# A change to a kernel

A Trainium2 kernel in Tile. Each change is traced through the code before it is run; then its result is given, and at the end why.

## The inputs

From the reference program:

~~~python
D_MODEL = 1024
BATCH = 1
SEQ = 1024
DEPTH = 1
DEC_BATCH = 1
DEC_SEQ = 32
PAST_LEN = 512
CHUNK = 64
D_MIX = 2 * D_MODEL
D_A = D_MIX // 4
D_B = D_MIX // 2
D_C = D_MIX // 4
CONV_A_W = 3
SSM_HEAD_DIM = 64
SSM_HEADS = D_B // SSM_HEAD_DIM
SSM_GROUPS = 2
SSM_STATE = 128
CONV_B_W = 4
D_XBC = D_B + 2 * SSM_GROUPS * SSM_STATE
SSD_CHUNK = CHUNK
CONV_C_W = 31
D_FF = ((8 * D_MODEL // 3 + 127) // 128) * 128
CONV_F_W = 3
D_IN = 3 * D_A + D_B + D_XBC + SSM_HEADS + 2 * D_C
EPS = 1e-5
kernel_name = 'hybrid_stream_encoder_step'
_first_inputs = setup_inputs
_narrow_inputs = setup_inputs
~~~

The reference program's inputs, by name, type and shape:

~~~text
x_prompt: float32 [1, 1024, 1024]
x_sample: float32 [1, 32, 1024]
state_conv_a: float32 [1, 1, 2, 512]
state_ssm: float32 [1, 1, 16, 64, 128]
state_conv_b: float32 [1, 1, 3, 1536]
state_conv_c: float32 [1, 1, 30, 512]
state_conv_ffn: float32 [1, 1, 2, 2816]
norm_mix_g: float32 [1, 1024]
w_in: float32 [1, 1024, 5136]
conv_a_w: float32 [1, 3, 512]
conv_b_w: float32 [1, 4, 1536]
conv_b_bias: float32 [1, 1536]
dt_bias: float32 [1, 16]
a_log: float32 [1, 16]
d_skip: float32 [1, 16]
ssm_norm_g: float32 [1, 1024]
conv_c_w: float32 [1, 31, 512]
conv_c_bias: float32 [1, 512]
ln_c_g: float32 [1, 512]
ln_c_b: float32 [1, 512]
w_out: float32 [1, 2048, 1024]
norm_ffn_g: float32 [1, 1024]
w_up: float32 [1, 1024, 5632]
conv_ffn_w: float32 [1, 3, 2816]
w_down: float32 [1, 2816, 1024]
final_norm_g: float32 [1024]
~~~

## The kernel

This version passes the check below. Parts that the changes do not touch are left out, as marked.

~~~python
from collections import deque
from contextlib import ExitStack
import concourse.bass as bass
import concourse.tile as tile
from concourse import mybir
from concourse.masks import make_identity
F32 = mybir.dt.float32
F32R = mybir.dt.float32r
ALU = mybir.AluOpType
AF = mybir.ActivationFunctionType
PSUM = bass.MemoryType.PSUM
DRAM = bass.MemoryType.DRAM
P = 128
D = 1024
# ... lines 15 to 25 stand in the diff
        self.credit = 0.0
    def add(self, gen, front=False):
        (self.tasks.appendleft if front else self.tasks.append)(gen)
    def pump(self, amount):
        self.credit = min(self.credit + amount, amount + 1.0)
        while self.tasks and self.credit > 0:
# ... lines 32 to 37 stand in the diff
        for _ in gen:
            pass
        if gen in self.tasks:
            self.tasks.remove(gen)
    def drain(self):
        while self.tasks:
            if next(self.tasks[0], None) is None:
                self.tasks.popleft()
# ... lines 46 to 56 left out
):
    nc = tc.nc
    v, act, pe, pool = nc.vector, nc.scalar, nc.tensor, nc.gpsimd
    ctx = ExitStack()
    with ctx:
        const = ctx.enter_context(tc.tile_pool(name="const", bufs=1))
# ... lines 63 to 73 stand in the diff
        ones = const.tile([P, P], F32, name="ones")
        v.memset(ones, 1.0)
        tri = const.tile([P, P], F32, name="tri")
        pool.affine_select(out=tri, in_=ones, compare_op=ALU.is_ge, fill=0.0, base=0,
# ... lines 78 to 84 stand in the diff
            return w[0, r0:r0 + D, c:c + P].rearrange("(k p) m -> p k m", p=P)
        units = []
        for f in range(4):
            units.append(("c_gate", f, [cols(w_in, 0, COL_G + 512 + f * P)]))
# ... lines 89 to 94 left out
        XBC = [8, 10, 0, 1, 2, 3, 9, 11, 4, 5, 6, 7]
# ... lines 96 to 119 left out
        index = {(kind, i): n for n, (kind, i, _) in enumerate(units)}
        raw, parts = {}, {}
        def load(n):
            if n >= len(units) or n in raw or n in parts:
                return
            kind, i, srcs = units[n]
            r = slot(1024, name=f"raw{n}")
            if kind == "dt":
                dma(out=r[:, 0:128].rearrange("p (k m) -> p k m", m=16),
                    in_=w_in[0, :, COL_DT:COL_DT + 16].rearrange("(k p) m -> p k m", p=P))
            else:
                dst = r.rearrange("p (k m) -> p k m", m=P)
                step = 8 // len(srcs)
                for j, s in enumerate(srcs):
                    dma(out=dst[:, j * step:(j + 1) * step, :], in_=s)
            raw[n] = r
# ... lines 136 to 155 left out
        def weights(n, ahead=1):
# ... lines 157 to 164 left out
        bg = Background()
        deferred = []
        ticks = []
# ... lines 168 to 174 left out
        psum = ExitStack()
        gps = psum.enter_context(tc.tile_pool(name="gps", bufs=3, space=PSUM))
        ops = psum.enter_context(tc.tile_pool(name="ops", bufs=1, space=PSUM))
        def bank(tag):
# ... lines 179 to 201 stand in the diff
            else:
# ... lines 203 to 209 stand in the diff
        def gapped(buf, k, c0, w):
            return [(o, n, (2 * k + t if s else k + t)) for o, t, n, s in split_tokens(c0, w)]
        def run_pieces(k):
            return [(0, 0, NP), (NP, NP + k, NS)]
        def conv_steps(out, buf, k, w_of, bias=None):
            L = NP + k + NS
            if bias is None:
                v.tensor_scalar(out=out[:, 0:L], in0=buf[:, 0:L], scalar1=w_of(0), scalar2=None,
                                op0=ALU.mult)
            else:
                v.tensor_scalar(out=out[:, 0:L], in0=buf[:, 0:L], scalar1=w_of(0), scalar2=bias,
                                op0=ALU.mult, op1=ALU.add)
            yield 0.7
            for j in range(1, k + 1):
                v.scalar_tensor_tensor(out=out[:, 0:L], in0=buf[:, j:j + L], scalar=w_of(j),
                                       in1=out[:, 0:L], op0=ALU.mult, op1=ALU.add)
                yield 1.35
        def pcol(c):
            return par[:, c:c + 1]
        def token_rows(t):
            return (x_prompt[0, t * P:(t + 1) * P, :], P) if t < 8 else (x_sample[0], NS)
        xt = []
        def load_x(t):
            src, n = token_rows(t)
            x = slot(1024, name=f"x{t}")
# ... lines 235 to 242 stand in the diff
             ("b_c", conv_c_bias[0].rearrange("(f p) -> f p", p=P), 4)],
            [("st_c", state_conv_c[0, 0].rearrange("k (f p) -> (k f) p", p=P), 120),
             ("g_ln", ln_c_g[0].rearrange("(f p) -> f p", p=P), 4),
             ("b_ln", ln_c_b[0].rearrange("(f p) -> f p", p=P), 4)],
            [("w_b", conv_b_w[0].rearrange("k (f p) -> (k f) p", p=P), 48),
# ... lines 248 to 250 left out
             ("st_a", state_conv_a[0, 0].rearrange("k (f p) -> (k f) p", p=P), 8),
# ... lines 252 to 328 stand in the diff
            pool.tensor_copy(buf[:, k + NP:2 * k + NP], st)
        def take_state(pack, buf, k, f):
            pool.tensor_copy(pack[:, 0, :, f], buf[:, NP:NP + k])
            pool.tensor_copy(pack[:, 1, :, f], buf[:, NP + k + NS:NP + 2 * k + NS])
        def give_state(pack, k, F, outs, tag):
            for j, dst in enumerate(outs):
# ... lines 335 to 337 left out
                act.activation(s[0:k * F, 0:P], b[0:k * F, 0:P], AF.Copy)
                dma(out=dst[0, 0].rearrange("k (f p) -> (k f) p", p=P), in_=s[0:k * F, 0:P])
        scope = ExitStack()
# ... lines 341 to 365 stand in the diff
            vt = slot(T, name="vt")
# ... lines 367 to 370 left out
            def e_v(j, c0, w, ps, vt=vt):
                act.activation(vt[:, c0:c0 + w], ps[:, 0:w], AF.Copy)
            def e_c(j, c0, w, ps, vt=vt, buf=buf, uc=uc, f=f):
# ... lines 374 to 379 left out
            def e_b(j, c0, w, ps, uc=uc, ya=ya, f=f):
                for o, t, n, s in split_tokens(c0, w):
                    u = t + 2 if s else t
                    v.tensor_tensor(out=ya[:, t:t + n], in0=ps[:, o:o + n], in1=uc[:, u:u + n],
# ... lines 384 to 399 stand in the diff
        etot = const.tile([P, 144], F32, name="etot")
        acd = dram.tile([16, T], F32, name="acd")
        ecd = dram.tile([16, T], F32, name="ecd")
        def dt_steps():
            wk = slot(1024, name="dtwork")
# ... lines 405 to 416 stand in the diff
            v.tensor_tensor(out=x[0:NS, 128:144], in0=b[0:NS, 128:144], in1=dtb[0:NS, :], op=ALU.add)
            v.scalar_tensor_tensor(out=e, in0=x, scalar=-1.0, in1=x, op0=ALU.mult, op1=ALU.max)
            act.activation(e, e, AF.Exp, scale=-1.0)
            yield 1.0
# ... lines 421 to 435 left out
            v.tensor_copy(dtv[0:NS, 128:144], x[0:NS, 128:144])
            dap = slot(288, name="dap")
            d3 = dap.rearrange("p (t h) -> p t h", h=32)
            v.memset(dap, 0.0)
# ... lines 440 to 446 stand in the diff
            pe.matmul(bd[:, 1], ones, d3[:, :, 0:16], start=True, stop=True)
            v.tensor_scalar(out=nacum, in0=b[:, 0:144], scalar1=-1.0, scalar2=None, op0=ALU.mult)
# ... lines 449 to 455 stand in the diff
                b = bank(tag)
                ts = range(4 * j, min(4 * j + 4, 9))
                o = 0
                for t in ts:
# ... lines 460 to 467 left out
        dt_task = dt_steps()
        bg.add(dt_task, front=True)
        xbc = {}
# ... lines 471 to 480 left out
        b_tasks = {}
        def xbc_unit(i):
            buf = slot(T + 6, name=f"bb{i}")
            put_state(buf, 3, "st_b", i, 12)
# ... lines 485 to 491 stand in the diff
        yc = []
        def layer_norm():
            a = cacc
# ... lines 495 to 539 left out
        y2 = [(g, c) for g in range(2) for c in range(9)]
        ssd = {"phase": 0, "j": 0}
        live = {}
        spool = []
        def chunk_cols(c):
            return (c * P, P) if c < 8 else (NP, NS)
        def s_fetch(j):
            if j >= len(y2):
                return
            g, c = y2[j]
            c0, q = chunk_cols(c)
            e = slot(1024, name="E")
            e3 = e[:, 0:8 * q].rearrange("p (h q) -> p h q", q=q)
            dma(out=e3[0:q], in_=acd[8 * g:8 * g + 8, c0:c0 + q].partition_broadcast(q))
            pool.affine_select(out=e3[0:q], in_=e3[0:q], compare_op=ALU.is_ge, fill=-1e30, base=0,
# ... lines 555 to 561 stand in the diff
                        in_=src[half].partition_broadcast(64))
            live[j] = {"e": e3, "ea": ea}
        state = {}
        def s_a(j):
            g, c = y2[j]
            c0, q = chunk_cols(c)
            xT = bank("xT")
            mb = bank("misc")
            for i in range(4):
                pe.transpose(xT[0:q, i * P:(i + 1) * P], xbc[4 * g + i][:, c0:c0 + q], ident)
            pe.transpose(mb[0:q, 0:P], xbc[8 + g][:, c0:c0 + q], ident)
            pe.matmul(mb[0:q, P:P + q], xbc[8 + g][:, c0:c0 + q], xbc[10 + g][:, c0:c0 + q],
                      start=True, stop=True)
            live[j].update(xT=xT, mb=mb)
        def s_b(j):
            g, c = y2[j]
            c0, q = chunk_cols(c)
            d = live[j]
            h0 = 16 * c + 8 * g
            xd = spool[0].tile([P, 512], F32, tag="xd", bufs=2, name="xd")
            v.tensor_tensor(out=xd[0:q].rearrange("p (h e) -> p h e", e=64),
                            in0=d["xT"][0:q].rearrange("p (h e) -> p h e", e=64),
                            in1=dtv[0:q, h0:h0 + 8].unsqueeze(2).to_broadcast([q, 8, 64]), op=ALU.mult)
            bt = spool[0].tile([P, P], F32, tag="bt", bufs=2, name="bt")
            act.activation(bt[0:q, :], d["mb"][0:q, 0:P], AF.Copy)
            xe = spool[0].tile([P, 512], F32, tag="xe", bufs=2, name="xe")
            pool.tensor_tensor(out=xe[0:q].rearrange("p (h e) -> p h e", e=64),
# ... lines 589 to 598 stand in the diff
            d = live[j]
            v.tensor_tensor(out=d["e"][0:q], in0=d["e"][0:q],
                            in1=d["mb"][0:q, P:P + q].unsqueeze(1).to_broadcast([q, 8, q]), op=ALU.mult)
        def s_d(j):
            g, c = y2[j]
# ... lines 604 to 609 stand in the diff
                for i in range(4):
                    pe.matmul(yo[:, i * q:(i + 1) * q], S[:, i * P:(i + 1) * P], cm, start=True, stop=True)
                d["yo"] = yo
            yd = bank("yd")
            for h in range(8):
# ... lines 615 to 623 stand in the diff
            d = live.pop(j)
            h0 = 16 * c + 8 * g
            if c == 0:
                S = state[g, False] = spool[0].tile([P, 512], F32, tag="S", bufs=2, name="S")
                v.tensor_copy(S, d["st"])
# ... lines 629 to 634 left out
                v.tensor_tensor(out=S, in0=S, in1=d["st"], op=ALU.add)
# ... lines 636 to 639 left out
                v.tensor_tensor(out=y[:, 0:4 * q], in0=d["yo"][:, 0:4 * q], in1=d["ea"][:, 0:4 * q],
                                op=ALU.mult)
                v.tensor_tensor(out=y[:, 0:4 * q], in0=y[:, 0:4 * q], in1=d["yd"][:, 0:4 * q], op=ALU.add)
            for i in range(4):
                t = 4 * g + i
                o = xbc[t][:, c0:c0 + q]
                v.scalar_tensor_tensor(out=o, in0=o, scalar=dskip[:, t:t + 1], in1=y[:, i * q:(i + 1) * q],
                                       op0=ALU.mult, op1=ALU.add)
            if c >= 7:
                give_ssm(g, c == 8)
# ... lines 650 to 656 stand in the diff
                pe.transpose(b[:, i * P:(i + 1) * P], si[:, i, :], ident)
            S = state[g, True] = spool[0].tile([P, 512], F32, tag="S", bufs=2, name="S")
            v.tensor_copy(S, b)
        def give_ssm(g, sample):
            S = state.pop((g, sample))
# ... lines 662 to 713 stand in the diff
                q = slot(T, name="ysq") if ssb else slot(T, name="ssb")
                act.activation(q, xbc[t], AF.Square)
                if ssb:
                    v.tensor_tensor(out=ssb[0], in0=ssb[0], in1=q, op=ALU.add)
                    yield 1.3
                else:
                    ssb.append(q)
        def split_y(t):
# ... lines 722 to 757 stand in the diff
                s = small("zs")
                act.activation(s[:, 0:w], ps[:, 0:w], AF.Copy)
                def put():
                    dma(out=zd[t][:, c0:c0 + w], in_=s[:, 0:w])
# ... lines 762 to 771 stand in the diff
                y = yc[k - 4]
            else:
# ... lines 774 to 818 stand in the diff
            split_y(t)
        rb = slot(T, name="rb")
        for c0, w in CH:
            rms_factor(rb, ssb[0], c0, w, "misc")
        ssb.clear()
        rpool = scope.enter_context(tc.tile_pool(name="res", bufs=1))
        res, fH, fL = [], [], []
        ss2 = slot(T, name="ss2")
        yH = [gH[t] for t in range(8)]
        yL = [gL[t] for t in range(8)]
        gH.clear()
        gL.clear()
        for m in range(8):
# ... lines 832 to 837 left out
            def e_o2(j, c0, w, ps, m=m, r=r, a=a, b=b):
                s = small("o2")
                gk = pcol(at["gf"] + m)
# ... lines 841 to 844 left out
                v.scalar_tensor_tensor(out=b[:, c0:c0 + w], in0=rc, scalar=gk,
                                       in1=a[:, c0:c0 + w].bitcast(F32), op0=ALU.mult, op1=ALU.subtract)
                if m == 0:
                    act.activation(ss2[:, c0:c0 + w], rc, AF.Square)
                else:
# ... lines 850 to 856 stand in the diff
            rms_factor(rf, ss2, c0, w, "misc")
# ... lines 858 to 864 stand in the diff
        def up_group(fs):
            for f in fs:
# ... lines 867 to 875 left out
                        for _ in conv_steps(ca, buf, 2, lambda i: pcol(at["w_f"] + NF * i + f)):
# ... lines 877 to 881 left out
                def e_u(j, c0, w, ps):
                    for o, t, n, s in split_tokens(c0, w):
                        u = t + 2 if s else t
                        v.tensor_tensor(out=p[:, t:t + n], in0=ps[:, o:o + n], in1=ca[:, u:u + n],
# ... lines 886 to 892 stand in the diff
                mid[f] = (a, b)
        def down_group(fs, last=False):
            n0 = index["down", fs[0]]
            ws = [weights(n0 + i, 1) for i in range(len(fs))]
# ... lines 897 to 903 stand in the diff
                o = ps[:, 0:w]
                for i, ((hi, lo), (a, b)) in enumerate(zip(ws, ms)):
# ... lines 906 to 910 left out
                v.tensor_tensor(out=rc, in0=rc, in1=o, op=ALU.add)
                if last and m == 7:
                    final(j)
# ... lines 914 to 939 stand in the diff
            if g == len(GROUPS) - 1:
# ... lines 941 to 943 left out
        dma(out=gb, in_=final_norm_g.partition_broadcast(P))
        gbc.append(gb)
# ... lines 946 to 952 stand in the diff
        'norm_ffn_g', 'w_up', 'conv_ffn_w', 'w_down', 'final_norm_g']
_STATES = [(1, 1, 2, 512), (1, 1, 16, 64, 128), (1, 1, 3, 1536), (1, 1, 30, 512), (1, 1, 2, 2816)]
_OUTS = [(1, 1024, 1024), (1, 32, 1024)] + _STATES + _STATES
def kernel(**inputs):
# ... lines 957 to 961 left out
    for name in _INS:
        a = _np.ascontiguousarray(inputs[name])
        arrays[f"in_{name}_dram"] = a
        args.append(nc.dram_tensor(f"in_{name}_dram", a.shape, mybir.dt.from_np(a.dtype), kind="ExternalInput").ap())
    for i, shape in enumerate(_OUTS):
        args.append(nc.dram_tensor(f"out_{i}_dram", shape, F32, kind="ExternalOutput").ap())
    with tile.TileContext(nc) as tc:
        hybrid_stream_encoder_step(tc, *args)
    r = _run(nc, [arrays], core_ids=[0])
    return tuple(r.results[0][f"out_{i}_dram"] for i in range(len(_OUTS)))
~~~

## The check

Each version is built for the chip and then run in the instruction-level simulator with its race detector on. The run must end, and the outputs must be finite and agree with the reference within bounds. A version can fail by a data race, a semaphore race, a deadlock, NaN or inf, wrong values, a read of memory that it has not written, or a refusal by the build. The simulator fills memory that was never written with NaN and refuses most reads of bytes that still belong to an earlier tile. Tile gives a tile its slot at its first write; tiles of one tag take their slots in the order in which the code first writes them, while other ready work may be reordered; a deadlock over slots is found when the kernel is built.

## Change 1, to the kernel above

~~~diff
--- before.py
+++ after.py
@@ -15,11 +15,13 @@
 NP = 1024
 NS = 32
 T = NP + NS
-CH = [(0, 384), (384, 384), (768, 288)]
+CH = [(0, 256), (256, 384), (640, 416)]
+TILES = [(0, 1), (2, 3, 4), (5, 6, 7, 8)]
 FF = 2816
 NF = FF // P
 EPS = 1e-5
 COL_V, COL_B, COL_C, COL_Z, COL_X, COL_DT, COL_G = 0, 512, 1024, 1536, 2560, 4096, 4112
+PAUSE = float('inf')
 class Background:
     def __init__(self):
         self.tasks = deque()
@@ -32,6 +34,8 @@
             cost = next(self.tasks[0], None)
             if cost is None:
                 self.tasks.popleft()
+            elif cost is PAUSE:
+                self.credit = 0.0
             else:
                 self.credit -= cost
     def finish(self, gen):
@@ -63,11 +67,12 @@
         dram = ctx.enter_context(tc.tile_pool(name="dram", bufs=1, space=DRAM))
         stage = ctx.enter_context(tc.tile_pool(name="stage", bufs=4))
         slots = ctx.enter_context(tc.tile_pool(name="slots", bufs=SLOTS))
-        ctx.enter_context(tc.manual_schedule())
+        if MANUAL:
+            ctx.enter_context(tc.manual_schedule())
         def slot(cols, dtype=F32, name="s"):
             return slots.tile([P, cols], dtype, tag="s", name=name)
         def small(name, bufs=4):
-            return stage.tile([P, 384], F32, tag="c", name=name)
+            return stage.tile([P, 416], F32, tag="c", name=name)
         dma = nc.sync.dma_start
         ident = const.tile([P, P], F32, name="ident")
         make_identity(nc, ident)
@@ -78,7 +83,7 @@
                            pattern=[[1, P]], channel_multiplier=-1)
         eps = const.tile([P, 1], F32, name="eps")
         v.memset(eps, EPS)
-        par = const.tile([P, 512], F32, name="par")
+        par = const.tile([P, 520], F32, name="par")
         sel = const.tile([P, 16], F32, name="sel")
         v.tensor_tensor(out=sel, in0=ident[:, 0:16], in1=ident[:, 32:48], op=ALU.add)
         def cols(w, r0, c):
@@ -179,23 +184,21 @@
             if tag == "g":
                 return gps.tile([P, 512], F32, tag="g", name="g")
             return ops.tile([P, 512], F32, tag=tag, name=tag)
-        def product(n, aH, aL, evac, amount, kouter=False, ahead=1):
+        def three(o, hi, lo, aH, aL, k, first, last, c0, w):
+            x, y = aH[k][:, c0:c0 + w], aL[k][:, c0:c0 + w]
+            pe.matmul(o, hi[:, k, :], x, start=first, stop=False)
+            if lo is None:
+                pe.matmul(o, hi[:, k, :], y, start=False, stop=last)
+                return
+            pe.matmul(o, hi[:, k, :], y, start=False, stop=False)
+            pe.matmul(o, lo[:, k, :], x, start=False, stop=last)
+        def product(n, aH, aL, evac, amount, kouter=False, ahead=1, K=tuple(range(8))):
             hi, lo = weights(n, ahead)
-            K = range(len(aH))
-            last = len(aH) - 1
-            def three(ps, k, c0, w):
-                o = ps[:, 0:w]
-                pe.matmul(o, hi[:, k, :], aH[k][:, c0:c0 + w], start=(k == 0), stop=False)
-                if lo is None:
-                    pe.matmul(o, hi[:, k, :], aL[k][:, c0:c0 + w], start=False, stop=(k == last))
-                    return
-                pe.matmul(o, hi[:, k, :], aL[k][:, c0:c0 + w], start=False, stop=False)
-                pe.matmul(o, lo[:, k, :], aH[k][:, c0:c0 + w], start=False, stop=(k == last))
             if kouter:
                 banks = [bank("g") for _ in CH]
                 for k in K:
                     for ps, (c0, w) in zip(banks, CH):
-                        three(ps, k, c0, w)
+                        three(ps[:, 0:w], hi, lo, aH, aL, k, k == K[0], k == K[-1], c0, w)
                 for j, (c0, w) in enumerate(CH):
                     evac(j, c0, w, banks[j])
                     tick(amount)
@@ -203,7 +206,7 @@
                 for j, (c0, w) in enumerate(CH):
                     ps = bank("g")
                     for k in K:
-                        three(ps, k, c0, w)
+                        three(ps[:, 0:w], hi, lo, aH, aL, k, k == K[0], k == K[-1], c0, w)
                     evac(j, c0, w, ps)
                     tick(amount)
             del parts[n]
@@ -235,8 +238,8 @@
             dma(out=x[0:n, :], in_=src)
             xt.append(x)
         ROWS = [
-            [("gm", norm_mix_g[0].rearrange("(f p) -> f p", p=P), 8),
-             ("w_f", conv_ffn_w[0].rearrange("k (f p) -> (k f) p", p=P), 66),
+            [("gm", norm_mix_g[0].rearrange("(f p) -> f p", p=P), 8)],
+            [("w_f", conv_ffn_w[0].rearrange("k (f p) -> (k f) p", p=P), 66),
              ("st_f", state_conv_ffn[0, 0].rearrange("k (f p) -> (k f) p", p=P), 44),
              ("gf", norm_ffn_g[0].rearrange("(f p) -> f p", p=P), 8)],
             [("w_c", conv_c_w[0].rearrange("k (f p) -> (k f) p", p=P), 124),
@@ -252,77 +255,99 @@
              ("g_s", ssm_norm_g[0].rearrange("(f p) -> f p", p=P), 8)],
         ]
         at = {}
-        rows_t = []
-        def load_rows(i):
+        rows_t = {}
+        def load_rows(i, start=dma):
             r = const.tile([P, P], F32, tag="rows", bufs=2, name=f"rows{i}")
             n = 0
+            base = 0 if i == 0 else P * i - 120
             for name, src, k in ROWS[i]:
-                dma(out=r[n:n + k, :], in_=src)
-                at[name] = P * i + n
+                start(out=r[n:n + k, :], in_=src)
+                at[name] = base + n
                 n += k
-            rows_t.append((r, n))
+            rows_t[i] = (r, n, base)
         def turn_rows(i):
-            r, n = rows_t[i]
+            r, n, base = rows_t[i]
             b = bank("misc")
             pe.transpose(b[:, 0:n], r[0:n, :], ident[0:n, 0:n])
-            v.tensor_copy(par[:, P * i:P * i + n], b[:, 0:n])
-        load_rows(0)
-        for t in range(3):
+            v.tensor_copy(par[:, base:base + n], b[:, 0:n])
+        for t in TILES[0]:
             load_x(t)
         load(0)
-        load_rows(1)
         load(1)
-        for t in range(3, 6):
+        for t in TILES[1]:
             load_x(t)
-        for t in range(6, 9):
+        load(2)
+        load(3)
+        for t in TILES[2]:
             load_x(t)
-        turn_rows(0)
-        turn_rows(1)
+        load_rows(0, nc.scalar.dma_start)
+        hH = [slot(T, F32R, name=f"hH{k}") for k in range(8)]
+        hL = [slot(T, F32R, name=f"hL{k}") for k in range(8)]
+        ssx = const.tile([P, 16], F32, name="ssx")
+        hxs = {}
+        def normalize(t, on_vector):
+            n = P if t < 8 else NS
+            h = hxs[t] = slot(1024, name=f"hx{t}")
+            r = ssx[0:n, t:t + 1]
+            x = xt[t][0:n, :]
+            if on_vector:
+                v.scalar_tensor_tensor(out=h[0:n, :], in0=x, scalar=1.0, in1=x, op0=ALU.mult,
+                                       op1=ALU.mult, accum_out=r)
+            else:
+                act.activation(h[0:n, :], x, AF.Square, accum_out=r)
+            act.activation(r, r, AF.Sqrt, scale=1.0 / D, bias=eps[0:n])
+            yield
+            v.reciprocal(out=r, in_=r)
+            v.tensor_scalar(out=h[0:n, :], in0=x, scalar1=r, scalar2=None, op0=ALU.mult)
+        def turn(j, k, tag):
+            c0, w = CH[j]
+            b = bank(tag)
+            o = 0
+            for t in TILES[j]:
+                n = P if t < 8 else NS
+                pe.transpose(b[:, o:o + n], hxs[t][0:n, k * P:(k + 1) * P], ident[0:n, 0:n])
+                o += n
+            gk = pcol(at["gm"] + k)
+            act.activation(hH[k][:, c0:c0 + w], b[:, 0:w], AF.Copy, scale=gk)
+            v.scalar_tensor_tensor(out=hL[k][:, c0:c0 + w], in0=b[:, 0:w], scalar=gk,
+                                   in1=hH[k][:, c0:c0 + w].bitcast(F32),
+                                   op0=ALU.mult, op1=ALU.subtract)
+        def prepare(j):
+            steps = [normalize(t, i % 2 == 1) for i, t in enumerate(TILES[j])]
+            for g in steps:
+                next(g)
+            yield
+            for g in steps:
+                next(g, None)
+            yield
+            for k in range(8):
+                turn(j, k, ("xT", "misc", "yo", "yd", "st")[k % 5])
+                if k in (3,):
+                    yield
+        with tc.manual_schedule():
+            act.activation(ssx[:, 15:16], eps, AF.Sqrt)
+            turn_rows(0)
+            steps = [normalize(t, t == 1) for t in TILES[0]]
+            for g in steps:
+                next(g)
+            for g in steps:
+                next(g, None)
+            for k in range(8):
+                turn(0, k, ("xT", "misc", "yo", "yd", "st", "xT", "misc", "yo")[k])
+                if k == 0:
+                    convert(0)
         dskip = const.tile([P, 8], F32, name="dskip")
         dtb = const.tile([P, 16], F32, name="dtb")
         ahd = const.tile([P, 16], F32, name="ahd")
-        hH = [slot(T, F32R, name=f"hH{k}") for k in range(8)]
-        hL = [slot(T, F32R, name=f"hL{k}") for k in range(8)]
-        ssx = const.tile([P, 16], F32, name="ssx")
-        banks_all = ["g", "xT", "g", "misc", "g", "yo", "yd", "st"]
-        for j, (c0, w) in enumerate(CH):
-            ts = range(3 * j, 3 * j + 3)
-            hx = []
-            for t in ts:
-                n = P if t < 8 else NS
-                h = slot(1024, name=f"hx{t}")
-                act.activation(h[0:n, :], xt[t][0:n, :], AF.Square, accum_out=ssx[0:n, t:t + 1])
-                act.activation(ssx[0:n, t:t + 1], ssx[0:n, t:t + 1], AF.Sqrt, scale=1.0 / D,
-                               bias=eps[0:n])
-                v.reciprocal(out=ssx[0:n, t:t + 1], in_=ssx[0:n, t:t + 1])
-                v.tensor_scalar(out=h[0:n, :], in0=xt[t][0:n, :], scalar1=ssx[0:n, t:t + 1],
-                                scalar2=None, op0=ALU.mult)
-                hx.append((h, n))
-            if j == 0:
-                convert(0)
-            for k in range(8):
-                b = bank(banks_all[k])
-                o = 0
-                for h, n in hx:
-                    pe.transpose(b[:, o:o + n], h[0:n, k * P:(k + 1) * P], ident[0:n, 0:n])
-                    o += n
-                gk = pcol(at["gm"] + k)
-                act.activation(hH[k][:, c0:c0 + w], b[:, 0:w], AF.Copy, scale=gk)
-                v.scalar_tensor_tensor(out=hL[k][:, c0:c0 + w], in0=b[:, 0:w], scalar=gk,
-                                       in1=hH[k][:, c0:c0 + w].bitcast(F32),
-                                       op0=ALU.mult, op1=ALU.subtract)
-            if j == 0:
-                convert(1)
-        del xt
-        load_rows(2)
-        load_rows(3)
-        turn_rows(2)
-        turn_rows(3)
-        for half in range(2):
-            dma(out=dskip[64 * half:64 * half + 64, :],
-                in_=d_skip[0].rearrange("(t h) -> h t", h=2)[half].partition_broadcast(64))
-        dma(out=dtb, in_=dt_bias[0].partition_broadcast(P))
-        dma(out=ahd, in_=a_log[0].partition_broadcast(P))
+        def load_vectors():
+            for i in (2, 3, 4, 1):
+                load_rows(i)
+                turn_rows(i)
+            for half in range(2):
+                dma(out=dskip[64 * half:64 * half + 64, :],
+                    in_=d_skip[0].rearrange("(t h) -> h t", h=2)[half].partition_broadcast(64))
+            dma(out=dtb, in_=dt_bias[0].partition_broadcast(P))
+            dma(out=ahd, in_=a_log[0].partition_broadcast(P))
         def put_state(buf, k, name, f, F):
             pool.memset(buf[:, 0:k], 0.0)
             st = par[:, at[name]:at[name] + k * F].rearrange("p (k f) -> p k f", f=F)[:, :, f]
@@ -341,25 +366,78 @@
         cpool = scope.enter_context(tc.tile_pool(name="cbuf", bufs=1))
         cpack = cpool.tile([P, 2, 30, 4], F32, name="cpack")
         cacc = []
+        c_tasks = []
         def conv_c(f, buf):
             a = slot(NP + 30 + NS, name=f"cacc{f}")
             cacc.append(a)
-            yield from conv_steps(a, buf, 30, lambda j: pcol(at["w_c"] + 4 * j + f),
-                                  pcol(at["b_c"] + f))
-        for f in range(4):
-            buf = cpool.tile([P, 60 + T], F32, name=f"cb{f}")
-            put_state(buf, 30, "st_c", f, 4)
-            sg = slot(T, name="sg")
-            def gate(j, c0, w, ps, sg=sg):
+            steps = conv_steps(a, buf, 30, lambda j: pcol(at["w_c"] + 4 * j + f), pcol(at["b_c"] + f))
+            while True:
+                with tc.high_priority(offset=PRIO[2]):
+                    c = next(steps, None)
+                if c is None:
+                    return
+                yield c
+        bufs = [cpool.tile([P, 60 + T], F32, name=f"cb{f}") for f in range(4)]
+        sgs = {}
+        def e_gate(f):
+            sgs[f] = sg = slot(T, name="sg")
+            def evac(j, c0, w, ps):
                 act.activation(sg[:, c0:c0 + w], ps[:, 0:w], AF.Sigmoid)
-            def val(j, c0, w, ps, sg=sg, buf=buf):
+            return evac
+        def e_val(f):
+            sg, buf = sgs.pop(f), bufs[f]
+            def evac(j, c0, w, ps):
                 for o, n, b in gapped(buf, 30, c0, w):
                     v.tensor_tensor(out=buf[:, b:b + n], in0=ps[:, o:o + n],
                                     in1=sg[:, c0 + o:c0 + o + n], op=ALU.mult)
-            product(index["c_gate", f], hH, hL, gate, 2.9)
-            product(index["c_val", f], hH, hL, val, 2.4)
-            take_state(cpack, buf, 30, f)
-            bg.add(conv_c(f, buf))
+            return evac
+        def after_val(f):
+            put_state(bufs[f], 30, "st_c", f, 4)
+            take_state(cpack, bufs[f], 30, f)
+            c_tasks.append(conv_c(f, bufs[f]))
+            bg.add(c_tasks[-1])
+        def first_products():
+            ns = [index["c_gate", 0], index["c_val", 0], index["c_gate", 1], index["c_val", 1]]
+            evacs = [e_gate(0), e_val(0), e_gate(1), e_val(1)]
+            for j, (c0, w) in enumerate(CH):
+                nxt = prepare(j + 1) if j < 2 else iter(())
+                for q in range(4):
+                    hi, lo = (convert(ns[q]), parts[ns[q]])[1]
+                    ps = bank("g")
+                    if j == 0 and q == 0:
+                        for k in range(8):
+                            for x in (hH, hL):
+                                pe.matmul(ps[:, 0:w], hi[:, k, :], x[k][:, c0:c0 + w],
+                                          start=(k == 0 and x is hH), stop=False)
+                        for k in range(8):
+                            pe.matmul(ps[:, 0:w], lo[:, k, :], hH[k][:, c0:c0 + w], start=False,
+                                      stop=(k == 7))
+                    else:
+                        for k in range(8):
+                            three(ps[:, 0:w], hi, lo, hH, hL, k, k == 0, k == 7, c0, w)
+                    evacs[q](j, c0, w, ps)
+                    if j == 0 and q < 3:
+                        convert(ns[q + 1])
+                    if j == 0 and q == 3:
+                        load_vectors()
+                    next(nxt, None)
+                for _ in nxt:
+                    pass
+                if j == 0:
+                    load(4)
+                if j == 1:
+                    load(5)
+                    convert(4)
+            for n in ns:
+                del parts[n]
+        first_products()
+        del xt
+        after_val(0)
+        after_val(1)
+        for f in (2, 3):
+            product(index["c_gate", f], hH, hL, e_gate(f), PUMP[0])
+            product(index["c_val", f], hH, hL, e_val(f), PUMP[1])
+            after_val(f)
         apack = const.tile([P, 2, 2, 4], F32, name="apack")
         yad = [dram.tile([P, T], F32, name=f"yad{f}") for f in range(4)]
         for f in range(4):
@@ -384,16 +462,16 @@
                                     op=ALU.mult)
                 if j == 2:
                     deferred.append(lambda: dma(out=yad[f], in_=ya))
-            product(index["a_v", f], hH, hL, e_v, 2.9)
-            product(index["a_c", f], hH, hL, e_c, 1.4)
+            product(index["a_v", f], hH, hL, e_v, PUMP[2])
+            product(index["a_c", f], hH, hL, e_c, PUMP[3])
             take_state(apack, buf, 2, f)
-            product(index["a_b", f], hH, hL, e_b, 2.3)
+            product(index["a_b", f], hH, hL, e_b, PUMP[4])
         give_state(cpack, 30, 4, (p_conv_c, s_conv_c), "yo")
         give_state(apack, 2, 4, (p_conv_a, s_conv_a), "yd")
         dts = slot(T, name="dts")
         def e_dt(j, c0, w, ps):
             act.activation(dts[:, c0:c0 + w], ps[:, 0:w], AF.Copy)
-        product(index["dt", 0], hH, hL, e_dt, 2.0)
+        product(index["dt", 0], hH, hL, e_dt, PUMP[5])
         dtv = const.tile([P, 144], F32, name="dtv")
         dend = const.tile([P, 144], F32, name="dend")
         nacum = const.tile([P, 144], F32, name="nacum")
@@ -405,12 +483,12 @@
             x, e, r, s, q, m = (wk[:, 144 * i:144 * i + 144] for i in range(6))
             b = bank("misc")
             v.memset(wk, 0.0)
-            act.activation(ahd, ahd, AF.Exp)
+            tc.keep_in_program_order(act.activation(ahd, ahd, AF.Exp))
             for t in range(9):
                 n = P if t < 8 else NS
                 pe.matmul(b[0:n, 16 * t:16 * t + 16], dts[:, t * P:t * P + n], sel,
                           start=True, stop=True)
-            yield 1.0
+            yield PAUSE
             v.tensor_tensor(out=x[:, 0:128].rearrange("p (t h) -> p t h", h=16),
                             in0=b[:, 0:128].rearrange("p (t h) -> p t h", h=16),
                             in1=dtb.unsqueeze(1).to_broadcast([P, 8, 16]), op=ALU.add)
@@ -440,7 +518,7 @@
             v.scalar_tensor_tensor(out=d3[:, :, 0:16], in0=dtv.rearrange("p (t h) -> p t h", h=16),
                                    scalar=-1.0, in1=ahd.unsqueeze(1).to_broadcast([P, 9, 16]),
                                    op0=ALU.mult, op1=ALU.mult)
-            yield 2.0
+            yield PAUSE
             b = bank("misc")
             bd = b[:, 0:288].rearrange("p (a t h) -> p a t h", a=2, h=16)
             pe.matmul(bd[:, 0], tri, d3[:, :, 0:16], start=True, stop=True)
@@ -449,7 +527,7 @@
             v.tensor_tensor(out=dend, in0=b[:, 144:288], in1=nacum, op=ALU.add)
             act.activation(etot, b[:, 144:288], AF.Exp)
             act.activation(dend, dend, AF.Exp)
-            yield 1.0
+            yield PAUSE
             ac = slot(T, name="ac")
             ec = slot(T, name="ec")
             for j, tag in enumerate(("yo", "yd", "st")):
@@ -485,7 +563,7 @@
             def evac(j, c0, w, ps):
                 for o, n, b in gapped(buf, 3, c0, w):
                     act.activation(buf[:, b:b + n], ps[:, o:o + n], AF.Copy)
-            product(index["xbc", i], hH, hL, evac, 2.9)
+            product(index["xbc", i], hH, hL, evac, PUMP[6])
             take_state(bpack, buf, 3, i)
             b_tasks[i] = conv_b(i, buf)
             bg.add(b_tasks[i], front=True)
@@ -555,7 +633,7 @@
                                pattern=[[0, 8], [1, q]], channel_multiplier=-1)
             ea = None
             if c > 0:
-                ea = spool[0].tile([P, 512], F32, tag="ea", bufs=2, name="ea")
+                ea = spool[0].tile([P, 512], F32, tag="ea", bufs=3, name="ea")
                 src = ecd[8 * g:8 * g + 8, c0:c0 + q].rearrange("(i h) q -> h i q", h=2)
                 for half in range(2):
                     dma(out=ea[64 * half:64 * half + 64, 0:4 * q].rearrange("p (i q) -> p i q", q=q),
@@ -589,10 +667,14 @@
                                in0=xd[0:q].rearrange("p (h e) -> p h e", e=64),
                                in1=dend[0:q, h0:h0 + 8].unsqueeze(2).to_broadcast([q, 8, 64]),
                                op=ALU.mult)
+            d.update(xd=xd, bt=bt, xe=xe)
+        def s_exp(j):
+            g, c = y2[j]
+            c0, q = chunk_cols(c)
+            h0 = 16 * c + 8 * g
+            e = live[j]["e"]
             for h in range(8):
-                act.activation(d["e"][0:q, h, :], d["e"][0:q, h, :], AF.Exp,
-                               bias=nacum[0:q, h0 + h:h0 + h + 1])
-            d.update(xd=xd, bt=bt, xe=xe)
+                act.activation(e[0:q, h, :], e[0:q, h, :], AF.Exp, bias=nacum[0:q, h0 + h:h0 + h + 1])
         def s_c(j):
             g, c = y2[j]
             c0, q = chunk_cols(c)
@@ -604,6 +686,8 @@
             c0, q = chunk_cols(c)
             d = live[j]
             cm = xbc[10 + g][:, c0:c0 + q]
+            st = d["st"] = bank("st")
+            pe.matmul(st, d["bt"][0:q, :], d["xe"][0:q, :], start=True, stop=True)
             if c > 0:
                 S = state[g, c == 8]
                 yo = bank("yo")
@@ -615,9 +699,7 @@
                 o = 64 * (h % 2)
                 pe.matmul(yd[o:o + 64, (h // 2) * q:(h // 2 + 1) * q], d["xd"][0:q, 64 * h:64 * h + 64],
                           d["e"][0:q, h, :], start=True, stop=True)
-            st = bank("st")
-            pe.matmul(st, d["bt"][0:q, :], d["xe"][0:q, :], start=True, stop=True)
-            d.update(yd=yd, st=st)
+            d.update(yd=yd)
         def s_e(j):
             g, c = y2[j]
             c0, q = chunk_cols(c)
@@ -650,7 +732,7 @@
             if c == 7:
                 take_ssm(g)
         def take_ssm(g):
-            si = spool[0].tile([P, 4, P], F32, tag="ssi", bufs=1, name="ssi")
+            si = slot(512, name="ssi").rearrange("p (t n) -> p t n", n=P)
             dma(out=si, in_=state_ssm[0, 0].rearrange("(t h) p n -> (h p) t n", h=2)[:, 4 * g:4 * g + 4, :])
             b = bank("st")
             for i in range(4):
@@ -662,52 +744,55 @@
             b = bank("yo")
             for i in range(4):
                 pe.transpose(b[:, i * P:(i + 1) * P], S[:, i * P:(i + 1) * P], ident)
-            so = spool[0].tile([P, 4, P], F32, tag="ssi", bufs=1, name="sso")
+            so = slot(512, name="sso").rearrange("p (t n) -> p t n", n=P)
             act.activation(so.rearrange("p t n -> p (t n)"), b, AF.Copy)
             dst = (s_ssm if sample else p_ssm)[0, 0].rearrange("(t h) p n -> (h p) t n", h=2)
             dma(out=dst[:, 4 * g:4 * g + 4, :], in_=so)
         def ssd_tick():
-            j, ph = ssd["j"], ssd["phase"]
-            n = len(y2)
-            if j > n:
-                return
-            if ph == 0:
-                if j < n and y2[j] == (1, 0):
-                    for i in (9, 11, 4, 5, 6, 7):
-                        bg.finish(b_tasks[i])
+            j, n = ssd["j"], len(y2)
+            if ssd["phase"] == 0:
+                if j < n:
+                    s_a(j)
                 if j > 0:
                     s_d(j - 1)
                 if j < n:
-                    s_a(j)
-            elif ph == 1:
+                    s_b(j)
+                    s_c(j)
+            else:
+                if j + 1 < n:
+                    s_exp(j + 1)
                 if j > 0:
                     s_e(j - 1)
-                s_fetch(j + 1)
-                if j < n:
-                    s_b(j)
-                else:
-                    ticks.clear()
-                    ssd["j"] = n + 1
+                if j + 2 < n:
+                    s_fetch(j + 2)
                 if j == 9:
                     bg.add(gate_y(0))
-            else:
-                s_c(j)
-            ssd["phase"] = (ph + 1) % 3
-            if ph == 2:
+                if j == n:
+                    ticks.clear()
+                    bg.add(gate_y(1))
+                    scope.close()
                 ssd["j"] += 1
+            ssd["phase"] ^= 1
         zd = [dram.tile([P, T], F32, name=f"zd{t}") for t in range(8)]
         z_done = set()
         gH, gL = {}, {}
         ssb = []
         def gate_y(g):
+            zs = {}
+            def fetch(t):
+                zs[t] = slot(T, name="zr")
+                dma(out=zs[t], in_=zd[t])
             for i in range(4):
                 t = 4 * g + i
                 while t not in z_done:
-                    yield 100.0
-                z = slot(T, name="zr")
-                dma(out=z, in_=zd[t])
-                yield 100.0
-                yield 100.0
+                    yield PAUSE
+                if i == 0:
+                    fetch(t)
+                    yield PAUSE
+                    yield PAUSE
+                if i < 3:
+                    fetch(t + 1)
+                z = zs.pop(t)
                 act.activation(z, z, AF.Silu)
                 v.tensor_tensor(out=xbc[t], in0=xbc[t], in1=z, op=ALU.mult)
                 yield 1.3
@@ -722,36 +807,36 @@
             gk = pcol(at["g_s"] + t)
             gH[t] = slot(T, F32R, name=f"gH{t}")
             gL[t] = slot(T, F32R, name=f"gL{t}")
-            act.activation(gH[t], xbc[t], AF.Copy, scale=gk)
-            v.scalar_tensor_tensor(out=gL[t], in0=xbc[t], scalar=gk, in1=gH[t].bitcast(F32),
-                                   op0=ALU.mult, op1=ALU.subtract)
+            with tc.high_priority(offset=PRIO[1]):
+                act.activation(gH[t], xbc[t], AF.Copy, scale=gk)
+                v.scalar_tensor_tensor(out=gL[t], in0=xbc[t], scalar=gk, in1=gH[t].bitcast(F32),
+                                       op0=ALU.mult, op1=ALU.subtract)
             del xbc[t]
         def rms_factor(dst, src, c0, w, tag):
             b = bank(tag)
             pe.matmul(b[:, 0:w], ones, src[:, c0:c0 + w], start=True, stop=True)
             act.activation(dst[:, c0:c0 + w], b[:, 0:w], AF.Sqrt, scale=1.0 / D, bias=eps)
             v.reciprocal(out=dst[:, c0:c0 + w], in_=dst[:, c0:c0 + w])
-        ln_added = False
-        for n, i in enumerate(XBC):
+        for i in XBC:
             xbc_unit(i)
-            if n == 6:
-                bg.finish(dt_task)
-                for k in (8, 10, 0, 1, 2, 3):
-                    bg.finish(b_tasks[k])
-                todo, deferred[:] = deferred[:], []
-                for fn in todo:
-                    fn()
-                while len(cacc) < 4 or bg.tasks:
-                    if next(bg.tasks[0], None) is None:
-                        bg.tasks.popleft()
-                    if not bg.tasks:
-                        break
-                scope.close()
-                scope = ExitStack()
-                spool.append(scope.enter_context(tc.tile_pool(name="scan", bufs=1)))
-                bg.add(layer_norm())
+        for task in c_tasks:
+            bg.finish(task)
+        scope.close()
+        scope = ExitStack()
+        spool.append(scope.enter_context(tc.tile_pool(name="scan", bufs=1)))
+        bg.add(layer_norm())
+        def start_scan():
+            ssd["wait"] = ssd.get("wait", 3) - 1
+            if ssd["wait"] == 2:
                 s_fetch(0)
-                ticks.append(ssd_tick)
+            elif ssd["wait"] == 1:
+                for task in b_tasks.values():
+                    bg.finish(task)
+                s_fetch(1)
+            else:
+                s_exp(0)
+                ticks[:] = [ssd_tick]
+        ticks.append(start_scan)
         give_state(bpack, 3, 12, (p_conv_b, s_conv_b), "g")
         for t in range(8):
             def e_z(j, c0, w, ps, t=t):
@@ -762,10 +847,12 @@
                     if j == 2:
                         z_done.add(t)
                 deferred.append(put)
-            product(index["z", t], hH, hL, e_z, 1.5, kouter=(t == 7))
+            product(index["z", t], hH, hL, e_z, PUMP[7], kouter=(t == 7))
         del hH, hL
+        left = 0.0
         while len(yc) < 4:
-            next(bg.tasks[0])
+            left += next(bg.tasks[0])
+        print("left before o1", left) if DEBUG else None
         oH, oL = [], []
         for k in (4, 5, 6, 7, 0, 1, 2, 3):
             if k >= 4:
@@ -774,45 +861,54 @@
                 y = slot(T, name=f"yar{k}")
                 dma(out=y, in_=yad[k])
             a, b = slot(T, F32R, name=f"oH{k}"), slot(T, F32R, name=f"oL{k}")
-            act.activation(a, y, AF.Copy)
-            v.tensor_tensor(out=b, in0=y, in1=a.bitcast(F32), op=ALU.subtract)
+            with tc.high_priority(offset=PRIO[0]):
+                act.activation(a, y, AF.Copy)
+                v.tensor_tensor(out=b, in0=y, in1=a.bitcast(F32), op=ALU.subtract)
             oH.append(a)
             oL.append(b)
         yc.clear()
         oH = oH[4:] + oH[:4]
         oL = oL[4:] + oL[:4]
         r1d = [dram.tile([P, T], F32, name=f"r1d{m}") for m in range(8)]
-        xs_pool = const.tile([NS, D], F32, name="xsm")
-        dma(out=xs_pool, in_=x_sample[0])
-        for m in range(8):
-            xm = slot(1024, name="xm")
+        xs_row = slot(1024, name="xsr")
+        dma(out=xs_row[0:NS, :], in_=x_sample[0])
+        xms = {}
+        def load_xm(m):
+            xm = xms[m] = slot(1024, name="xm")
             dma(out=xm.rearrange("p (t d) -> p t d", d=P),
                 in_=x_prompt[0].rearrange("(t p) d -> p t d", p=P)[:, :, m * P:(m + 1) * P])
+        load_xm(0)
+        for m in range(8):
+            xm = xms.pop(m)
+            if m < 7:
+                load_xm(m + 1)
             def e_o1(j, c0, w, ps, m=m, xm=xm):
-                b = bank("g")
-                for i in range(3):
-                    t = 3 * j + i
+                b = bank("g" if ticks and m else "misc")
+                for i, t in enumerate(TILES[j]):
                     if t < 8:
                         pe.transpose(b[:, i * P:(i + 1) * P], xm[:, t * P:(t + 1) * P], ident)
                     else:
-                        pe.transpose(b[:, i * P:i * P + NS], xs_pool[:, m * P:(m + 1) * P],
+                        pe.transpose(b[:, i * P:i * P + NS], xs_row[0:NS, m * P:(m + 1) * P],
                                      ident[0:NS, 0:NS])
                 s = small("xts")
                 act.activation(s[:, 0:w], b[:, 0:w], AF.Copy)
                 r = small("r1")
                 v.tensor_tensor(out=r[:, 0:w], in0=ps[:, 0:w], in1=s[:, 0:w], op=ALU.add)
                 deferred.append(lambda: dma(out=r1d[m][:, c0:c0 + w], in_=r[:, 0:w]))
-            product(index["o1", m], oH, oL, e_o1, 2.0, kouter=False)
-            if m == 7:
-                del xm
+            product(index["o1", m], oH, oL, e_o1, PUMP[8], kouter=(m in (0, 7)), K=(4, 5, 6, 7, 0, 1, 2, 3))
+        del xm, xs_row
         while ticks:
             ssd_tick()
         for fn in deferred:
             fn()
         deferred.clear()
-        bg.add(gate_y(1))
-        bg.drain()
-        scope.close()
+        left = 0.0
+        while bg.tasks:
+            c = next(bg.tasks[0], None)
+            left += 0 if c in (None, PAUSE) else c
+            if c is None:
+                bg.tasks.popleft()
+        print("left before o2", left) if DEBUG else None
         scope = ExitStack()
         del oH, oL
         for t in range(8):
@@ -850,7 +946,7 @@
                     q = small("o2q")
                     act.activation(q[:, 0:w], rc, AF.Square)
                     v.tensor_tensor(out=ss2[:, c0:c0 + w], in0=ss2[:, c0:c0 + w], in1=q[:, 0:w], op=ALU.add)
-            product(index["o2", m], yH, yL, e_o2, 0.0)
+            product(index["o2", m], yH, yL, e_o2, 0.0, kouter=(m == 0))
         del yH, yL
         rf = slot(T, name="rf")
         for c0, w in CH:
@@ -858,7 +954,8 @@
         del ss2, rb
         psum.close()
         psum = ExitStack()
-        gps = psum.enter_context(tc.tile_pool(name="gps2", bufs=8, space=PSUM))
+        gps = psum.enter_context(tc.tile_pool(name="gps2", bufs=BANKS, space=PSUM))
+        fps = psum.enter_context(tc.tile_pool(name="fps", bufs=8 - BANKS, space=PSUM))
         fpack = const.tile([P, 2, 2, NF], F32, name="fpack")
         mid = {}
         gbc = []
@@ -886,7 +983,7 @@
                                         op=ALU.mult)
                 product(index["gate", f], fH, fL, e_g, 0.0)
                 take_state(fpack, buf, 2, f)
-                product(index["up", f], fH, fL, e_u, 0.0)
+                product(index["up", f], fH, fL, e_u, 0.0, ahead=(2 if f % 2 and f > 1 else 1))
                 a, b = slot(T, F32R, name=f"mH{f}"), slot(T, F32R, name=f"mL{f}")
                 act.activation(a, p, AF.Copy)
                 v.tensor_tensor(out=b, in0=p, in1=a.bitcast(F32), op=ALU.subtract)
@@ -897,7 +994,7 @@
             ms = [mid.pop(f) for f in fs]
             order = [(m, j) for m in range(8) for j in range(3)]
             if last:
-                order = [(m, j) for j in range(3) for m in range(8)]
+                order = [(m, j) for j in (2, 1, 0) for m in range(8)]
             for m, j in order:
                 c0, w = CH[j]
                 ps = bank("g")
@@ -914,26 +1011,25 @@
             for i in range(len(fs)):
                 del parts[n0 + i]
         def final(j):
-            for t in range(3 * j, 3 * j + 3):
+            for u, t in enumerate(TILES[j]):
                 n = P if t < 8 else NS
                 y = slot(1024, name="y")
-                b = [bank("g") for _ in range(2)]
+                b = [fps.tile([P, 512], F32, tag="f", name="f") for _ in range(2)]
                 for k in range(8):
                     pe.transpose(b[k // 4][0:n, (k % 4) * P:(k % 4 + 1) * P], res[k][:, t * P:t * P + n], ident)
-                q = ssx[:, 0:16]
+                q = ssx[0:n, 2 * u:2 * u + 2]
                 for i in range(2):
                     act.activation(y[0:n, 512 * i:512 * i + 512], b[i][0:n, :], AF.Square,
-                                   accum_out=q[0:n, 2 * (t % 3) + i:2 * (t % 3) + i + 1])
-                r = q[0:n, 8 + t % 3:9 + t % 3]
-                v.tensor_tensor(out=r, in0=q[0:n, 2 * (t % 3):2 * (t % 3) + 1],
-                                in1=q[0:n, 2 * (t % 3) + 1:2 * (t % 3) + 2], op=ALU.add)
+                                   accum_out=q[:, i:i + 1])
+                r = ssx[0:n, 8 + u:9 + u]
+                v.tensor_tensor(out=r, in0=q[:, 0:1], in1=q[:, 1:2], op=ALU.add)
                 act.activation(r, r, AF.Sqrt, scale=1.0 / D, bias=eps[0:n])
                 v.reciprocal(out=r, in_=r)
                 for i in range(2):
                     v.scalar_tensor_tensor(out=y[0:n, 512 * i:512 * i + 512], in0=b[i][0:n, :], scalar=r,
                                            in1=gbc[0][0:n, 512 * i:512 * i + 512], op0=ALU.mult, op1=ALU.mult)
-                dst = y_prompt[0, t * P:(t + 1) * P, :] if t < 8 else y_sample[0]
-                dma(out=dst, in_=y[0:n, :])
+                    dst = y_prompt[0, t * P:(t + 1) * P, :] if t < 8 else y_sample[0]
+                    dma(out=dst[:, 512 * i:512 * i + 512], in_=y[0:n, 512 * i:512 * i + 512])
         up_group(GROUPS[0])
         for g in range(1, len(GROUPS)):
             up_group(GROUPS[g])
@@ -946,7 +1042,12 @@
         down_group(GROUPS[-1], last=True)
         psum.close()
         scope.close()
-SLOTS = 43
+SLOTS = 44
+PUMP = (3.3, 2.9, 3.3, 2.0, 2.8, 3.3, 3.3, 2.0, 2.0)
+DEBUG = False
+MANUAL = False
+PRIO = (0, 0, 0)
+BANKS = 4
 _INS = ['x_prompt', 'x_sample', 'state_conv_a', 'state_ssm', 'state_conv_b', 'state_conv_c',
         'state_conv_ffn', 'norm_mix_g', 'w_in', 'conv_a_w', 'conv_b_w', 'conv_b_bias', 'dt_bias',
         'a_log', 'd_skip', 'ssm_norm_g', 'conv_c_w', 'conv_c_bias', 'ln_c_g', 'ln_c_b', 'w_out',
~~~

### Trace

1. The diff in order:
- `CH` becomes 256/384/416, with `TILES` and `PAUSE`; `pump` zeroes credit on `PAUSE`.
- `manual_schedule` becomes optional; `small` tiles grow to 416 columns, `par` to 520.
- `three` moves out of `product`, and `product` takes `K`.
- `ROWS` splits into five lists, with bases `P*i-120`.
- The prologue becomes `normalize`/`turn`/`prepare`/`first_products`, holding four units while h is built.
- c units use `e_gate`/`e_val`/`after_val`. Three of the dt yields become `PAUSE`.
- Scan: `ea` gets 3 buffers, `s_exp` is split off, `st` moves first in `s_d`, `ssi`/`sso` move to slots, and there are two phases.
- `gate_y` prefetches; `start_scan` replaces the `n == 6` block.
- o1: `xs_row`, `load_xm`, tags `g`/`misc`, k-outer at m 0 and 7.
- FFN: `gps2` and `fps` have four banks each; the last order and `final` change.
- Constants: `SLOTS=44`, `MANUAL=False`.

2. Chunk geometry. 256+384+416 = 1056 = `T`. Tiles (0,1) are 256 columns, (2,3,4) are 384, and (5,6,7,8) are 3*128+32 = 416. 416 fp32 is 1664 bytes, under the 2 KiB bank that the Trainium skill's PSUM page gives as the limit for one matmul output. `small` holds 416. The sample tokens still lie wholly in chunk 2, at offset 384. Closed.

3. Parameter columns. Row list 0 has 8 rows, at 0..7. List 1 has 66+44+8 = 118, base 8, ending at 126. List 2 has 124+4 = 128, base 136, ending at 264. List 3 has 120+4+4 = 128, ending at 392. List 4 has base 392 and at most 128 rows, ending at 520. No overlap, and `par` has 520. Is a name read before its row is turned? `gm` is turned by `turn_rows(0)` before the first `turn`. `st_c`, `w_c` and `b_c` are read from `after_val(0)`, which follows `first_products`, whose j=0, q=3 trip called `load_vectors()`. `ahd` and `dtb` are loaded there too. Closed.

4. Production of h. For j=0, `turn(0,k)` writes columns 0..255 of all eight `hH`/`hL`. During j=0 the generator steps once per q: squares, scaling, turns 0..3, turns 4..7, which exhausts it; the drain then finds nothing left. So columns 256..639 are traced before the j=1 matmuls. During j=1, `prepare(2)` does the same for 640..1055. For j=2 `nxt` is empty. Every column has a writer before its reader. `hxs` keeps Python references to nine tiles; does that hold slots? Tile generates releases that depend on the tile's accessors, so a dictionary entry is not an access. Closed on that description.

5. Statistics. `accum_out=r` on `v.scalar_tensor_tensor` writes an fp32 [n,1] cell in SBUF, giving the sum of x*x; both operands lie in SBUF from partition 0. The scratch `ssx[:,15:16]` is separate from columns 0..8. The same-engine dependence of the scale on `r`, which the reciprocal writes, needs a semaphore, as the Trainium skill's VectorE page warns; Tile tracks it. No fault seen in what is printed.

6. First products. For q=0 the group begins at `k == 0 and x is hH` and stops on the low-part pass at k=7. Each group has its own `g` bank and one start. `convert(ns[q+1])` follows evacuation, and a repeated `convert` occurs for j=1,2; its body is left out. `convert(0)` is already called in the prologue before `first_products`, so the repeat would have to be harmless for `parts` to survive. `load(0..3)` precede it, and `load(4)` precedes `convert(4)`. `e_gate(0)` is evaluated before `e_val(0)` pops `sgs[0]`.

7. Conv state. `put_state` now follows the evacuations. It writes `0:k` and `NP+k:NP+2k`; `gapped` writes k+t and 2k+t, so they are disjoint. The convolution is added only after `put_state`. Closed.

8. Does dt finish without `bg.finish(dt_task)`? It is put at the front before 12 xbc units, that is 36 ticks of 3.3. A unit brings 9.9 of credit; the visible conv cost is 0.7+3*1.35 = 4.75. Each `PAUSE` costs one tick. The explicit finishes of `c_tasks` come later, and dt is ahead of them in the queue. `acd`, `ecd`, `nacum` and `dend` are therefore written before `start_scan`.

9. Scan pipeline. Scan ticks 1..3 are fetch 0; finish b tasks and fetch 1; exp 0. Tick 4: `s_a(0)`, `s_b(0)`, `s_c(0)`. Tick 5: exp 1, fetch 2. Tick 6: `s_a(1)`, `s_d(0)`, `s_b(1)`, `s_c(1)`. Tick 7: exp 2, `s_e(0)`, fetch 3. `S` is updated by `s_e(j-1)` before `s_d(j)`. `ea` is live for j, j+1, j+2: three buffers, matching `bufs=3`. `xT` and `misc` from step j are consumed within the tick. At c=7 `take_ssm` takes `st` after `d["st"]` has been read. At j=18 `s_e(17)` precedes `scope.close()`, so no later scan tile is asked for. Closed.

10. `gate_y` checks only `t` but fetches `t+1`; can it read an unwritten `zd`? j=9, phase 1 is scan tick 5+18 = 23, inside z product 7. z tiles 0..3 are long finished. `gate_y(1)` is added at tick 5+36 = 41, after z's 24 ticks, so all eight are queued. The DRAM write-to-read order is Tile's dependency. Closed by the counts, given one deferred flush per tick (the body of `tick` is left out).

11. o1 with k-outer holds all three `g` banks. At m=0 the transpose bank is `misc`. At m=7 a fourth `g` would deadlock if `ticks` were non-empty. The scan needs 41 ticks; z gives 24 and m=0..6 give 21, total 45. `ticks` is empty, so the tag is `misc`. Closed with four ticks to spare. `K` starts at 4, and `k == K[0]` sets the start flag there; `oH` is reordered to 0..7, so indices match the weight rows.

12. `while len(yc) < 4: next(bg.tasks[0])` needs `layer_norm` at the front. c and b tasks are finished and `gate_y(0)` is appended behind it. Adding infinity to `left` is harmless.

13. FFN. 4+4 = 8 banks after the old PSUM pools close. `final` takes two `f` banks per tile and four exist. u reaches 3: sums in columns 0..7, results in 8..11, inside `ssx`'s 16. The order (2,1,0) calls `final(j)` after m=7 of that j.

14. Space. Growth: one slot, 4352 bytes (1086 columns, padded to a multiple of 32 bytes), 512 for stage, 32 for `par`, minus 4096 for `xsm`: 800 bytes. In scan, `ea` adds 2048 and `ssi` frees 2048. The total cannot be formed, since the `res` and other pool lines are left out. Slot pressure in z: h 16, xbc 12, cacc 4, E 3, weights about 6, plus layer-norm temporaries, about 44. That is the narrow place; the norm's lines are left out, and `SLOTS` grew by one.

15. Weighing. No printed line gives a certain fault. The riskiest new access is the k-outer o1 evacuation, closed by `"g" if ticks and m else "misc"` and the count 45 against 41. What remains is slot pressure, the small space growth and unseen helper bodies. The forecast is a pass, with a slot deadlock at build as the main alternative.

Verdict before the run: it passes the check (chance of passing: 72 in 100).

### Result

The version passed the check.

## Why change 1 passed

A near version deadlocked:

~~~text
DeadlockException: Deadlock detected!
Tile g_5134 (needed by I-5135, InstMatmult from kernel.py::889) is waiting for a slot of tag 'g' (without tag= or offset=, a tile's tag is its name) of pool 'gps' (bufs=3); all of that tag's slots are held by g_5059, g_5060, g_5061.
[cut]
~~~

From that version to this one:

~~~diff
--- before.py
+++ after.py
@@ -884,5 +884,5 @@
                 load_xm(m + 1)
             def e_o1(j, c0, w, ps, m=m, xm=xm):
-                b = bank("g" if ticks else "misc")
+                b = bank("g" if ticks and m else "misc")
                 for i, t in enumerate(TILES[j]):
                     if t < 8:
@@ -1047,6 +1047,6 @@
 DEBUG = False
 MANUAL = False
-PRIO = (300, 300, -1000)
-BANKS = 6
+PRIO = (0, 0, 0)
+BANKS = 4
 _INS = ['x_prompt', 'x_sample', 'state_conv_a', 'state_ssm', 'state_conv_b', 'state_conv_c',
         'state_conv_ffn', 'norm_mix_g', 'w_in', 'conv_a_w', 'conv_b_w', 'conv_b_bias', 'dt_bias',
@@ -1067,5 +1067,5 @@
     for i, shape in enumerate(_OUTS):
         args.append(nc.dram_tensor(f"out_{i}_dram", shape, F32, kind="ExternalOutput").ap())
-    with tile.TileContext(nc, schedule_with_timeline_sim=True) as tc:
+    with tile.TileContext(nc) as tc:
         hybrid_stream_encoder_step(tc, *args)
     r = _run(nc, [arrays], core_ids=[0])
~~~

The narrowest place is `e_o1` in a k-outer product. `product` first takes `banks = [bank("g") for _ in CH]`, all three slots of `gps`, and each stays unread until its own evacuation. The first evacuation asks for a transpose bank, and its `v.tensor_tensor`, which reads `ps`, also reads `s`, copied from that bank, so a fourth `g` could never get a slot: every holder's release waits on a reader that itself needs such a bank.

At m=0 the scan still runs (24 z ticks of 41 are done), so `ticks` is non-empty. The near version's `bank("g" if ticks else "misc")` chooses `g` there. Its message fits: one `g` tile for an `InstMatmult` waits while three consecutively numbered tiles, `g_5059` to `g_5061`, hold all of `bufs=3`. Its `kernel.py::889`, counted from the hunk's first line 884, is the first `pe.transpose` in `e_o1`. Only m=0 is k-outer with `ticks` non-empty, so the fault is in that trip. The other differing lines (`PRIO`, `BANKS`, `schedule_with_timeline_sim`) neither add a slot to `gps` nor change the tag asked for. `and m` sends m=0 to `misc`, whose scan use ends inside one tick, as `s_b` and `s_c` read it there.

At m=7 only the emptiness of `ticks` protects: three starting ticks and 38 scan ticks make 41, and 24+21 = 45 have passed. For m=1 to 6, one product bank plus one transpose bank fit in three.

The rule comes from the code and the message: a tag cannot supply more unreleased tiles than its `bufs`.

The trace in hindsight. The forecast was right. Step 11 decided it: three `g` banks held, `misc` at m=0, and `ticks` empty by 41 against 45 at m=7. The parameter bases (8, 136, 264, 392), the 800 bytes of growth and tick 23 for `gate_y(0)` recount correctly. Steps 6 and 10 leaned on the left-out bodies of `convert` and `tick`; step 11 also assumes one scan step per `tick`. Step 14's count of about 44 slots was an estimate. The pass settles that slots and space sufficed in this build and that repeated `convert` calls are harmless; timing on a chip was not run.

To carry over. When a product is made k-outer, add any bank its evacuation requests to those the product already holds, and evaluate a tag-choosing condition at each k-outer trip, including whether a background pipeline has ended by then.
